# A change to a kernel

A Trainium2 kernel in raw Bass. Each change is traced through the code before it is run; then its result is given, and at the end why.

## The inputs

From the reference program:

~~~python
D_MODEL = 1024
BATCH = 1
SEQ = 256
DEPTH = 2
CTX_LEN = 256
GRID_W = 64
N_EVEN = (DEPTH + 1) // 2
N_ODD = DEPTH // 2
A_GROUPS = 4
A_GROUP_DIM = 128
A_WIDTH = A_GROUPS * A_GROUP_DIM
A_CHUNK = 128
B_HEADS = 4
B_HEAD_DIM = 128
B_WIDTH = B_HEADS * B_HEAD_DIM
B_CONV = 3
GDN_CHUNK = 64
AB_SPLITS = (A_WIDTH, 2 * A_WIDTH, 2 * A_WIDTH + 3 * B_WIDTH, 2 * A_WIDTH + 4 * B_WIDTH,
             2 * A_WIDTH + 4 * B_WIDTH + 2 * B_HEADS)
AB_IN = 2 * A_WIDTH + 4 * B_WIDTH + 4 * B_HEADS
AB_MIX = A_WIDTH + B_WIDTH
C_HEADS = 8
C_NOPE = 128
C_ROPE = 64
C_VDIM = 128
C_Q_LORA = 384
C_KV_LORA = 256
C_IN = C_Q_LORA + C_KV_LORA + C_ROPE
Q_BLOCK = 128
ROPE_THETA = 10000.0
D_FF = 2816
FFN_CONV = 3
EPS = 1e-6
DEPTH_2 = 1
HEAD_DIM = 64
MIX_WIDTH = D_MODEL
N_HEADS_A = (MIX_WIDTH // 2) // HEAD_DIM
N_HEADS_B = (MIX_WIDTH // 2) // HEAD_DIM
D_NOPE = HEAD_DIM
D_ROPE = HEAD_DIM // 2
KV_RANK = 2 * HEAD_DIM
V_DIM = HEAD_DIM
IDX_HEADS = 8
IDX_DIM = HEAD_DIM
TOPK_MAX = 256
def setup_inputs(seed=0):
    out = dict(first_inputs(seed))
    for name, value in second_inputs(seed + 1).items():
        if name != "x":
            out[name + "_2"] = value
    return out
def setup_inputs(seed=0):
    import zlib
    import numpy as np
    out = dict(_drawn_inputs(seed))
    spreads = {}
    factors = {'a_ln_g': 5.429,
     'a_ln_b': 7.828,
     'b_norm_g': 3.759,
     'mla_q_norm_g': 8.0,
     'mla_kv_norm_g': 4.925,
     'kv_norm_g_2': 8.0,
     'norm_cross_g_2': 8.0,
     'norm_mem_g_2': 8.0,
     'norm_mlp_g_2': 9.67,
     'norm_final_g_2': 7.434}
    for name, (base, spread) in spreads.items():
        noise = np.random.default_rng([zlib.crc32(name.encode()), seed]).standard_normal(out[name].shape)
        drawn = base * np.exp(spread * noise) if base else spread * noise
        out[name] = __import__('jax').numpy.asarray(drawn.astype(out[name].dtype))
    for name, factor in factors.items():
        out[name] = (out[name] * factor).astype(out[name].dtype)
    return out
~~~

## The kernel

This version passes the check below. Parts that the changes do not touch are left out, as marked.

~~~python
import math
from contextlib import ExitStack
import concourse.bass as bass
from concourse import mybir
P = 128
D = 1024
KC = D // P
SEQ = 256
T2 = 2 * SEQ
D_FF = 2816
FC = D_FF // P
D_FF_2 = 4096
HEADS = 4
# ... lines 14 to 21 left out
COL_AT = {}
# ... lines 23 to 41 left out
STAGES = [("in0", 25, 25), ("out0", 8, 8), ("up0", 44, 44), ("dn0", 24, 8), ("in1", 6, 6), ("uq", 5, 12), ("ukv_k", 2, 8),
# ... lines 43 to 67 left out
A_FIRST = 16
A_COLS = 8
A_ALL = 96
STREAMED = A_ALL - A_FIRST
MOD_IN, MOD_UP = 24, 2 * FC
# ... lines 73 to 192 left out
    for name, nb, nt in STAGES:
# ... lines 194 to 207 left out
        elif name in ("in2_v", "xv"):
# ... lines 209 to 219 left out
def two_blocks_kernel(nc, x_in, mem_in, a_head, a_stream, cond_rows, w_stream, cols, gdn_tables, late_tables, ident, ws_t, bs_row, ln_rows, w_uk, w_uv, out):
    F32, F32R = mybir.dt.float32, mybir.dt.float32r
    ALU, ACT, AXES = mybir.AluOpType, mybir.ActivationFunctionType, mybir.AxisListType
    ds = bass.ds
    ctx = ExitStack()
    with ctx:
# ... lines 226 to 242 left out
        X = place("x", [P, KC, T2])
        C = place("cols_sb", [P, NCOLS])
# ... lines 245 to 248 left out
        STD = place("std", [P, T2])
        SM = place("small", [P, 72])
# ... lines 251 to 295 left out
        GC = place("g_cum", [P, 4, 2, 8])
# ... lines 297 to 310 left out
        TU = place("inv_u", [P, 4, HEADS, P])
# ... lines 312 to 314 left out
        S = place("state", [P, 2, HEADS, P])
# ... lines 316 to 333 left out
        KR = place("kr", [P, T2])
        MQ = place("mla_q", [P, 12, SEQ])
        KN = place("mla_k", [P, 8, T2])
        VT = place("mla_v", [P, 4, 1024])
# ... lines 338 to 372 left out
        PB = place("probs", [P, 3, T2])
        PT = place("probs_t", [P, 2, 4, P])
# ... lines 375 to 388 left out
        PL = [ctx.enter_context(nc.psum_tensor(f"proj{i}", [P, 512], F32)) for i in range(2)]
        BK = [ctx.enter_context(nc.psum_tensor(f"bank{i}", [P, 512], F32)) for i in range(6)]
# ... lines 391 to 402 left out
        def sem(name):
            return ctx.enter_context(nc.semaphore(name))
# ... lines 405 to 413 left out
        cond_ready, mod_ready, init, m_sum, m_rows, m_acc = map(
            sem, ("cond_ready", "mod_ready", "init", "m_sum", "m_rows", "m_acc"))
        rows_in = [sem(f"rows_in{i}") for i in range(2)]
        n_sq, n_early, n_ss, n_root, n_std, n_bc, n_xn, n_hi, n_lo = map(sem, ("n_sq", "n_early", "n_ss", "n_root", "n_std", "n_bc", "n_xn", "n_hi", "n_lo"))
        conv_mid, conv_done, silu_done, act_done, act_hi, act_lo = map(sem, ("conv_mid", "conv_done", "silu_done", "act_done", "act_hi", "act_lo"))
        dve_step, act_step = sem("dve_step"), sem("act_step")
        names = ("l2_sq l2_ss l2_log g_fac g_rows g_in g_soft g_tr g_tok g_cs g_cum g_exp gb_r gb_d gb_e gb_at gb_ax gb_q gb_k "
                 "gv_t gv_vb gv_k u_zero lv_ct lv_m lv_m1 lv_x lv_u lv_tu uw_ready u_out w_out on_sq on_ss on_root on_std on_bc on_n on_y on_hi y_b "
                 "vt_t vt_out ln_mean ln_sq ln_std ln_r ln_n ln_g ln_v sp_s sp_y sp_hi y_a").split()
        G = {n: sem(n) for n in names}
        sc_w, sc_v, sc_s, sc_state, sc_o, sc_out, sc_sd = ([sem(f"{n}{d}") for d in range(2)] for n in (
            "scan_w", "scan_v", "scan_s", "scan_state", "scan_o", "scan_out", "scan_sd"))
        names = ("rp_m rp_d at_s at_m at_p at_n at_t at_pt at_o at_hi at_y ol_out ol_o ix_l ix_r ix_a km_zero km_done we_t we_ready ct_t ct_out "
                 "ql_m ql_out").split()
        A = {n: sem(n) for n in names}
        class Layer:
# ... lines 430 to 436 stand in the diff
            def __init__(self, name, a0, e0, scale):
                self.name, self.a0, self.e0, self.scale = name, a0, e0, scale
# ... lines 439 to 448 stand in the diff
        QI, KI, WI, LAT_KV, QR, KRP, QB, KB, QN = 0, 4, 5, 6, 7, 9, 10, 14, 18
        ROPE2_TILES = [*range(QI, QI + 4), KI, QR, QR + 1, KRP, *range(QB, QB + 4), *range(KB, KB + 4)]
# ... lines 451 to 455 left out
        def rope_at(m):
            return [i for i, tile_ in enumerate(ROPE2_TILES) if tile_ == m - 2]
# ... lines 458 to 469 left out
        def q_decayed(st, q):
            tl, d = q // 2, q % 2
# ... lines 472 to 478 stand in the diff
            return (SQQ if j < 4 else SQK)[:, j % 4, :]
        def squares(name, k):
# ... lines 481 to 485 left out
            return TMP[:, k, :] if width == T2 else TMP[:, k, LAT]
# ... lines 487 to 490 left out
        HALVES = (slice(0, 64), slice(64, P))
# ... lines 492 to 498 left out
        NSTEP = len(LEVELS)
        block = ctx.enter_context(nc.Block())
        @block.tensor
        def _(pe):
# ... lines 503 to 581 left out
            def rows(st, q):
                tl, d, z = q // 2, q % 2, 4 * st + q
                tt = 2 * st + tl
                if st == 0 and q:
                    pe.wait_ge(G["gb_at"], z)
                    pe.wait_ge(G["gb_e"], 2 * z)
                elif q >= 2:
                    pe.wait_ge(G["gb_at"], z - 1)
# ... lines 590 to 595 left out
            def key_products(st, tl):
                tok = slice(st * SEQ + tl * P, st * SEQ + (tl + 1) * P)
                for h in range(HEADS):
                    mm(bank(2 + 2 * tl, 4, P)[:, h, :], QKV[:, 4 + h, tok], QKV[:, 4 + h, tok], start=True, stop=True)
                    last = mm(bank(3 + 2 * tl, 4, P)[:, h, :], QKV[:, 4 + h, tok], QKV[:, h, tok], start=True, stop=True)
                last.then_inc(G["gb_k"], 1)
# ... lines 602 to 626 stand in the diff
            pe.wait_ge(tile_out, 27)
            def values_keys(st, k):
                if k in TURNS[st]:
                    tl = TURNS[st].index(k)
                    pe.wait_ge(G["gb_e"], 8 * st + 8)
                    tok = slice(st * SEQ + tl * P, st * SEQ + (tl + 1) * P)
# ... lines 633 to 635 left out
                    elif st:
# ... lines 637 to 684 left out
            for st in range(2):
                if st:
                    for d in range(2):
                        pe.wait_ge(sc_state[d], 2)
                        pe.wait_ge(sc_out[d], 2)
                    for q in range(4):
                        rows(1, q)
                        if q < 2:
                            key_products(1, q)
                pe.wait_ge(G["gb_at"], 4 * st + 3)
                pe.wait_ge(G["gb_e"], 14 if st else 8)
                def first_product(k):
                    lev, q = LEVELS[k]
                    b, at = k % 2, NSTEP * st
                    if lev < NLEV - 1:
                        pe.wait_ge(G["lv_ct"], (NSTEP - 4) * st + k + 1)
                    out_ = BK[b][:, 0:4 * 64].rearrange("p (h j) -> p h j", h=HEADS)
                    if lev == 0:
                        if k >= 2:
                            pe.wait_ge(G["lv_tu"], at + k - 1)
                        for h in range(HEADS):
                            for x in HALVES:
                                last = mm(out_[x, h, :], CT[x, b, h, :], ID[x, x], start=True, stop=True)
                    else:
                        pe.wait_ge(G["lv_tu"], at + (k - 1 if k < 6 else k - 3))
# ... lines 710 to 718 left out
                def second_product(k):
                    lev, q = LEVELS[k]
                    b, at = k % 2, NSTEP * st
                    pe.wait_ge(G["lv_m1"], (NSTEP - 4) * st + k - 3)
                    if k >= 6:
                        pe.wait_ge(G["lv_tu"], at + k - 1)
# ... lines 725 to 836 left out
            def project(name, x, width, ready=None, loops=2, beside=None):
                if ready:
                    first_tiles(name, x, width, ready)
                    if beside:
                        norm_sum(beside)
                    for s in (2, 3):
                        tile(B0[name] + s, T0[name] + s, x, width)
                with pe.Fori(1 if ready else 0, loops) as i:
                    for s in range(4):
                        tile(B0[name] + s, T0[name] + s, x, width, 4 * i)
# ... lines 847 to 909 left out
            pe.wait_ge(tile_out, T0["out1"] + 2)
            def attend(ly, scores, values):
# ... lines 912 to 920 stand in the diff
                        for k in range(ly.kt):
                            last = nc.tensor.transpose(BK[2 + p % 2][:, k * P:(k + 1) * P], PB[:, p % 3, k * P:(k + 1) * P], ID[:])
                        last.then_inc(A["at_t"], 1)
                    if a >= 3:
                        p = a - 3
                        pe.wait_ge(A["at_pt"], ly.a0 + p + 1)
# ... lines 927 to 933 stand in the diff
                    for i in range(2):
                        last = scores(ly.pairs[a // 2][i], a % 2, BK[a % 2][:, i * SEQ:i * SEQ + (1 + a % 2) * P])
                    last.then_inc(A["at_s"], 1)
                if 2 <= a < ly.n + 2:
                    p = a - 2
                    nk = 1 + p % 2
                    pe.wait_ge(A["at_n"], ly.a0 + p + 1)
                    for i in range(2):
                        for k in range(nk):
                            at = i * SEQ + k * P
                            last = nc.tensor.transpose(BK[2 + p % 2][:, (i * nk + k) * P:(i * nk + k + 1) * P], PB[:, p % 3, at:at + P], ID[:])
                    last.then_inc(A["at_t"], 1)
                if 3 <= a < ly.n + 3:
                    p = a - 3
                    e, nk = p // 2, 1 + p % 2
                    pe.wait_ge(A["at_pt"], ly.a0 + p + 1)
                    if ly is DSA:
                        if p == 0:
                            pe.wait_ge(A["at_y"], DSA.e0)
                        if p % 2 == 0 and e >= 2:
                            pe.wait_ge(A["ol_out"], e - 1)
                    elif p == 0:
                        pe.wait_ge(A["at_y"], DIL.e0)
# ... lines 957 to 972 stand in the diff
            norm_sum("mix", 1, 0)
            norm_sum("final1", 0, 2)
            pe.wait_ge(n_std, NORM_I["mix"] + 2)
            for c, x in ((10, CTX), (8, LAT)):
                for t in range(2):
                    o = BK[0][:, x.start + t * P:x.start + (t + 1) * P]
                    last = mm(o, STD[:, c + t:c + t + 1].to_broadcast([P, P]), ID[:], start=True, stop=True)
            last.then_inc(n_bc, 2)
            def dil_scores(h, qt, o):
                q, po = slice(qt * P, (qt + 1) * P), 64 * (h % 2)
                return mm(o, PJ[po:po + 64, QB + h // 2, q], PJ[po:po + 64, KB + h // 2, 0:(1 + qt) * P], start=True, stop=True)
            def dil_values(h, qt, pt, nk):
                po, at = 64 * (h % 2), h // 2 % 2 * SEQ + qt * P
# ... lines 986 to 989 left out
            def index_logits(b):
                for c in index_at(b):
                    qt, h = c // 8, c % 8
                    po, w = 64 * (h % 2), (1 + c // 8) * P
                    if c >= 2:
                        pe.wait_ge(A["ix_r"], c - 1)
                    mm(index_bank(c)[:, 0:w], PJ[po:po + 64, QI + h // 2, qt * P:(qt + 1) * P], PJ[po:po + 64, KI, 0:w], start=True, stop=True).then_inc(A["ix_l"], 1)
# ... lines 997 to 1015 left out
            for j in range(SIDE):
# ... lines 1017 to 1023 left out
                if j < 4:
                    if j == 0:
                        pe.wait_ge(uk_in, 32)
                    for h in (2 * j, 2 * j + 1):
                        po = 64 * (h % 2)
# ... lines 1029 to 1045 left out
            def dsa_values(h, qt, pt, nk):
                at = h // 4 * SEQ + qt * P
# ... lines 1048 to 1050 left out
            def dsa_out(pair):
                pe.wait_ge(A["ol_out"], pair + 1)
                po = 64 * (pair % 2)
# ... lines 1054 to 1096 left out
        def _(sp):
# ... lines 1098 to 1159 left out
            for k in range(0, KC, 4):
                sp.wait_ge(n_xn, NORM_X0["final2"] + k + 4)
                sp.dma_start(out[:, k:k + 4, :], X[:, k:k + 4, LAT]).then_inc(out_done, 16)
            sp.wait_ge(out_done, 32)
        @block.gpsimd
        def _(pool):
# ... lines 1166 to 1169 left out
            nc.gpsimd.memset(PROD0[:, 0:1], 0.0).then_inc(m_acc, 1)
            nc.gpsimd.memset(PROD0[:, 1:2], 0.0).then_inc(m_acc, 1)
# ... lines 1172 to 1183 left out
            def decayed(st, q):
                tl, z = q // 2, 4 * st + q
                tok = slice(st * SEQ + tl * P, st * SEQ + (tl + 1) * P)
                pool.wait_ge(G["gb_e"], 2 * z + 2)
                if q % 2:
                    pool.wait_ge(G["gb_q"], z)
                    pool.wait_ge(G["gb_k"], 2 * st + tl + 1)
# ... lines 1191 to 1198 stand in the diff
                    decayed(1, 1)
                for k, (lev, q) in enumerate(LEVELS):
                    b = k % 2
                    if lev == 0:
                        pool.wait_ge(G["gb_at"], 4 * st + q + 1)
# ... lines 1204 to 1207 left out
                        mask = gtab("lev", (NLEV - 1) * (q % 2) + lev, 64).unsqueeze(1).to_broadcast([P, HEADS, 64])
                        nc.gpsimd.tensor_tensor(CT[:, b, :, :], AT[:, q, :, :], mask, ALU.mult).then_inc(G["lv_ct"], 1)
# ... lines 1210 to 1215 stand in the diff
                        pool.dma_start(WS[:], ws_t).then_inc(ws_in, 16)
                    if st == 0 and k == 10:
# ... lines 1218 to 1231 left out
            pool.dma_start(X[:, :, CTX], mem_in).then_inc(mem_ready, 16)
# ... lines 1233 to 1250 left out
        MODF = MOD[:].rearrange("p a b c d -> p (a b c d)")
# ... lines 1252 to 1270 left out
        def _(act):
            f = nc.scalar.activation
            steps = [0]
            def link(ins):
                steps[0] += 1
                ins.then_inc(act_step, 1)
                act.wait_ge(act_step, steps[0])
# ... lines 1278 to 1371 left out
            for t in range(GATES):
# ... lines 1373 to 1375 left out
                f(QKV[:, t, :], C1[:, t % 2, :], ACT.Silu).then_inc(silu_done, 1)
                if t < 8:
                    act.wait_ge(silu_done, t + 1)
                    f(squared(t), QKV[:, t, :], ACT.Square).then_inc(G["l2_sq"], 1)
            act.wait_ge(silu_done, 12)
            def gate_rows():
# ... lines 1382 to 1385 left out
                f(SM[:, 2:3], col("one"), ACT.Copy).then_inc(tile_out, 1)
# ... lines 1387 to 1389 left out
                f(GB[0:8, :], GB[0:8, :], ACT.Ln, bias=C[0:8, COL_AT["one"]:COL_AT["one"] + 1]).then_inc(G["g_in"], 1)
            def prelim_exp(st, q):
                z = 4 * st + q
                act.wait_ge(G["gb_d"], z + 1)
                f(DT[:, z % 2, :, :], DT[:, z % 2, :, :], ACT.Exp).then_inc(G["gb_e"], 1)
                if z >= 2:
                    act.wait_ge(G["gb_q"], z - 1)
                f(ER[:, z % 2, :, :], rows_banks(st, q)[0][:].rearrange("p (a b) -> p a b", a=HEADS), ACT.Exp).then_inc(G["gb_e"], 1)
            for t in range(GATES, 25):
                if t < 24:
                    split(t + 2)
                if t == GATES:
                    gate_rows()
                    act.wait_ge(G["l2_ss"], 8)
                    f(L2[:].rearrange("p t j -> p (t j)"), BK[4][:, 0:32], ACT.Ln, bias=col("eps")).then_inc(G["l2_log"], 1)
                elif t < GATE_AT:
                    done(t)
                    f(UV[:, t - UV_AT, :], PL[t % 2][:], ACT.Gelu).then_inc(tile_out, 1)
# ... lines 1408 to 1414 stand in the diff
                    prelim_exp(0, ROWS_AT[t])
            split(26)
            def values(st, k):
                for tl, at in enumerate(TURNS[st]):
                    if k - at in (1, 2):
                        y, d = 2 * st + tl, k - at - 1
                        act.wait_ge(G["gv_t"], y + 1)
                        for h in range(HEADS):
                            last = f(VB[:, 2 * tl + d, h, :], PL[0][:, h * P:(h + 1) * P], ACT.Identity, scale=GTOK[:, y, 32 + 4 * d + h:33 + 4 * d + h])
                        last.then_inc(G["gv_vb"], 1)
            def spatial_gate(k):
                if k in (10, 12):
                    for t in (k - 10, k - 9):
                        act.wait_ge(G["vt_t"], t + 1)
                        f(UV[:, 4:8, t * P:(t + 1) * P], PL[t % 2][:].rearrange("p (a b) -> p a b", a=4), ACT.Copy, accum_out=SM[:, 50 + t:51 + t]).then_inc(G["vt_out"], 1)
                if k in (14, 15):
                    act.wait_ge(G["ln_mean"], 1)
                    for t in (2 * k - 28, 2 * k - 27):
                        if t:
                            act.wait_ge(G["ln_sq"], t)
                        f(STD[:].rearrange("p (a b) -> p a b", a=4), UV[:, 4:8, t * P:(t + 1) * P], ACT.Square, bias=SM[:, 54 + t:55 + t], accum_out=SM[:, 58 + t:59 + t]).then_inc(G["ln_sq"], 1)
                if k == 16:
                    act.wait_ge(G["ln_sq"], 4)
                    f(SM[:, 58:62], SM[:, 58:62], ACT.Sqrt, scale=1.0 / 512, bias=col("eps")).then_inc(G["ln_std"], 1)
            def out_squares(st):
                f(ONQ[:], QKV[:, 8:12, st * SEQ:(st + 1) * SEQ], ACT.Square).then_inc(G["on_sq"], 1)
            def out_root(st):
                act.wait_ge(G["on_ss"], st + 1)
                f(SM[:, 64:72], OUT_BANKS[st][0][:, 0:8], ACT.Sqrt, scale=1.0 / P, bias=col("eps")).then_inc(G["on_root"], 1)
# ... lines 1444 to 1518 left out
            def project(name, evac, loops=2):
                with act.Fori(0, loops) as i:
                    for s in range(4):
                        split(B0[name] + s + lead(name), 4 * i)
                        evac(s, i)
# ... lines 1524 to 1547 left out
            def walk(name, place_of, beside=None):
                nb, nt = next((b, t) for s, b, t in STAGES if s == name)
                events = [(DONE_BLOCK[B0[name] + b], 0, b) for b in range(nb)] + [(DONE_TILE[T0[name] + t], 1, t) for t in range(nt)]
                for _, is_tile, j in sorted(events):
                    if is_tile:
                        o = place_of(j)
                        done(T0[name] + j)
                        f(o, PL[(T0[name] + j) % 2][:, 0:o.shape[1]], ACT.Copy).then_inc(tile_out, 1)
# ... lines 1556 to 1566 left out
            walk("uq", lambda m: MQ[:, m, :], beside_uq)
            norm_root("mem")
            walk("ukv_k", lambda m: KN[:, m, :], lambda m: norm_high("mem", (m,)))
            walk("ukv_v", lambda m: VT[:, m % 4, m // 4 * 512:(m // 4 + 1) * 512])
            def attend(ly, out_bank, out_chunks):
                for a in range(ly.steps):
                    w = ly.kt * P
                    if a < ly.n:
                        r = a % 3
# ... lines 1576 to 1582 stand in the diff
                        if ly.a0 + p >= 2:
                            act.wait_ge(A["at_o"], ly.a0 + p - 1)
                        f(PT[:, p % 2, 0:ly.kt, :], BK[2 + p % 2][:, 0:w].rearrange("p (k q) -> p k q", k=ly.kt), ACT.Copy).then_inc(A["at_pt"], 1)
                    if a >= ly.lag and (a - ly.lag) % ly.per == 0:
                        e = (a - ly.lag) // ly.per
                        act.wait_ge(A["at_o"], ly.a0 + ly.per * (e + 1))
                        f(out_chunks(HH, e), out_bank(e), ACT.Copy).then_inc(A["at_hi"], 1)
            def pair_step(ly, a, out_bank, out_chunk):
                if a < ly.n:
                    r, w = a % 3, (1 + a % 2) * P
                    act.wait_ge(A["at_m"], ly.a0 + a + 1)
                    act.wait_ge(A["at_t"], ly.a0 + max(0, a - 2))
                    for i in range(2):
                        last = f(PB[:, r, i * SEQ:i * SEQ + w], SX[:, a % 2, i, 0:w], ACT.Exp, bias=SA[:, 1, r, i:i + 1], accum_out=SA[:, 2, r, i:i + 1])
                    last.then_inc(A["at_p"], 1)
                if 2 <= a < ly.n + 2:
                    p = a - 2
                    nk = 1 + p % 2
                    act.wait_ge(A["at_t"], ly.a0 + p + 1)
                    act.wait_ge(A["at_o"], ly.a0 + p - 1)
                    f(PT[:, p % 2, 0:2 * nk, :], BK[2 + p % 2][:, 0:2 * nk * P].rearrange("p (k q) -> p k q", k=2 * nk), ACT.Copy).then_inc(A["at_pt"], 1)
                if ly is DSA and a >= 5 and a % 2 == 1 and (a - 5) // 2 < 4:
                    e = (a - 5) // 2
                    act.wait_ge(A["at_o"], ly.a0 + 2 * e + 2)
# ... lines 1607 to 1609 left out
                if a >= ly.lag and (a - ly.lag) % ly.per == 0:
                    e = (a - ly.lag) // ly.per
                    if ly is DSA:
                        act.wait_ge(A["ol_o"], 2 * e + 2)
# ... lines 1614 to 1620 stand in the diff
            act.wait_ge(n_ss, NORM_I["mix"] + 2)
            for t in range(2):
                last = f(STD[:, t:t + 1], SUMS[t][:, 0:1], ACT.Sqrt, scale=1.0 / D, bias=col("eps"))
            last.then_inc(n_root, 1)
            act.wait_ge(n_std, NORM_I["mix"] + 1)
            f(STD[:, 2:4], STD[:, 16:18], ACT.Sqrt, scale=1.0 / D, bias=col("eps")).then_inc(n_root, 1)
            norm_high("mix")
            for m in range(22):
                split(B0["in2"] + m + lead("in2"))
                done(T0["in2"] + m)
                f(PJ[:, m, :], PL[(T0["in2"] + m) % 2][:, 0:SEQ], ACT.Copy).then_inc(tile_out, 1)
# ... lines 1632 to 1640 left out
            for b in range(4):
# ... lines 1642 to 1644 left out
                if b == 3:
                    for m in range(2):
                        t = T0["in2_v"] + m
                        done(t)
                        f(VBK[:, m, :], PL[t % 2][:], ACT.Copy).then_inc(tile_out, 1)
# ... lines 1650 to 1652 left out
            for j in range(SIDE):
                if j < 8:
                    split(B0["xk"] + j + lead("xk"))
                    done(T0["xk"] + j)
                    f(KCR[:, j, :], PL[(T0["xk"] + j) % 2][:, 0:SEQ], ACT.Copy).then_inc(tile_out, 1)
# ... lines 1658 to 1700 left out
        def _(dve):
            v = nc.vector
            steps = [0]
            def link(ins):
                steps[0] += 1
                ins.then_inc(dve_step, 1)
                dve.wait_ge(dve_step, steps[0])
# ... lines 1708 to 1712 left out
            def modulation(first, n, b=None):
                bias = C[:, COL_AT["ada_b"] + first:COL_AT["ada_b"] + first + n].unsqueeze(2).to_broadcast([P, n, 2])
# ... lines 1715 to 1717 left out
            def gains(layer, which):
                at = COL_AT["norm1" if which == 0 else "norm2"] + KC * layer
# ... lines 1720 to 1726 left out
            def norm(name):
# ... lines 1728 to 1742 left out
                for k in range(nch):
                    src = norm_src(name, k)
                    o = TMP[:, k, 0:width] if name in SPLIT else src
                    if name in MODULATED:
                        for x, s in streams(name):
                            ins = v.scalar_tensor_tensor(o[:, x], src[:, x], GM[:, layer, part // 3, k, s:s + 1], BK[0][:, x], ALU.mult, ALU.mult)
                    else:
                        gain = {"cq": "mla_q", "ckv": "mla_kv"}.get(name, name)
                        ins = v.scalar_tensor_tensor(o, src, col(gain, k), BK[0][:, 0:width], ALU.mult, ALU.mult)
# ... lines 1752 to 1797 left out
            for m in range(A_FIRST - A_COLS):
# ... lines 1799 to 1801 left out
                for s, o in enumerate((PROD0[:], w)):
                    if m and s == 0:
                        dve.wait_ge(m_front, 2 * m - 1)
                    v.scalar_tensor_tensor(o, w, 1.0, CB0[:, s, :], ALU.mult, ALU.mult,
                                           accum_out=MODF[:, 2 * (A_COLS + m) + s:2 * (A_COLS + m) + s + 1]).then_inc(m_front, 1)
# ... lines 1807 to 1817 left out
            def mod_tile(j, cond, products, off=0):
                dve.wait_ge(a_landed[j % 2], 16 * (j // 2 + 1) + 8 * off)
                w = AR[:, j % 2, :]
                for s, o in enumerate((products[:], w)):
                    if s == 0:
                        dve.wait_ge(m_acc, 2 * j + 1 + 2 * off)
                    v.scalar_tensor_tensor(o, w, 1.0, cond[:, s, :], ALU.mult, ALU.mult,
                                           accum_out=MODF[:, ds(2 * (A_FIRST + j) + s + 2 * off, 1)]).then_inc(m_acc, 1)
# ... lines 1826 to 1839 left out
            def triangles(st, q):
# ... lines 1841 to 1845 left out
                link(v.tensor_tensor(dt, dt, rows_banks(st, q)[1][:].rearrange("p (a b) -> p a b", a=HEADS), ALU.mult))
                keys_ = bank(2 + 2 * tl, 4, P)
                for x in HALVES:
                    last = v.tensor_tensor(AT[x, q, :, :], keys_[x, :, x], dt[x, :, x], ALU.mult)
                last.then_inc(G["gb_at"], 1)
                x, y = first_half(q), last_half(q)
                v.tensor_tensor(AX[x, tl, :, :], keys_[x, :, y], dt[x, :, y], ALU.mult).then_inc(G["gb_ax"], 1)
# ... lines 1853 to 1880 stand in the diff
                    v.tensor_tensor(BR, BR, beta, ALU.mult).then_inc(G["g_fac"], 1)
                    dve.wait_ge(gdn_in, 16)
                if t in ROWS_AT:
                    decays(0, ROWS_AT[t])
                    triangles(0, ROWS_AT[t])
                mod_tile(t, CB0, PROD0)
            dve.wait_ge(m_acc, 2 + 2 * MOD_IN)
            link(modulation(A_FIRST, MOD_IN))
# ... lines 1889 to 1900 left out
            def spatial_gate(k):
                if k == 13:
                    dve.wait_ge(G["vt_out"], 4)
                    v.tensor_scalar(SM[:, 54:58], SM[:, 50:54], -1.0 / 512, None, ALU.mult).then_inc(G["ln_mean"], 1)
                if k == 17:
                    dve.wait_ge(G["ln_std"], 1)
                    v.reciprocal(SM[:, 58:62], SM[:, 58:62]).then_inc(G["ln_r"], 1)
                    dve.wait_ge(G["ln_r"], 1)
                    dve.wait_ge(ws_in, 48)
                if 18 <= k < 22:
                    t = k - 18
                    x = UV[:, 4:8, t * P:(t + 1) * P]
                    v.tensor_scalar(x, x, SM[:, 54 + t:55 + t], SM[:, 58 + t:59 + t], ALU.add, ALU.mult).then_inc(G["ln_n"], 1)
# ... lines 1914 to 1937 left out
            for st in range(2):
# ... lines 1939 to 1991 left out
                for k in range(2):
# ... lines 1993 to 1998 left out
                    for d in range(2 if n < 3 else 0):
                        dve.wait_ge(sc_s[d], n + 1)
                        if n:
                            dve.wait_ge(sc_sd[d], n)
                            ins = v.tensor_tensor(S[:, d, :, :], SD[:, d, :, :], bank(2 + d, 4, P), ALU.add)
# ... lines 2004 to 2006 left out
                    for d in range(2):
# ... lines 2008 to 2011 left out
                        ins = v.tensor_copy(o, new) if k == 0 else v.tensor_tensor(o, o, new, ALU.add)
# ... lines 2013 to 2022 left out
            def project(name, width=None, gate=None, loops=2):
                with dve.Fori(0, loops) as i:
                    for s in range(4):
                        if width:
                            add(name, s, gate, width, i, 4)
                        low(B0[name] + s + lead(name), 4 * i)
# ... lines 2029 to 2101 left out
            dve.wait_ge(m_acc, 2 + 2 * (MOD_IN + MOD_UP))
# ... lines 2103 to 2114 left out
            def rotate(tiles, r0, some):
                for i in some:
# ... lines 2117 to 2120 left out
                    link(v.tensor_tensor(x, x, ltab(cos), ALU.mult))
# ... lines 2122 to 2126 left out
            def attend(ly, out_bank, out_chunks):
                for a in range(ly.steps):
                    w = ly.kt * P
# ... lines 2130 to 2136 stand in the diff
                            v.tensor_scalar(SM[:, 20 + r:21 + r], SM[:, 16 + r:17 + r], -ly.scale, None, ALU.mult).then_inc(A["at_m"], 1)
                    if 1 <= a <= ly.n:
                        p = a - 1
                        r = p % 3
                        dve.wait_ge(A["at_p"], ly.a0 + p + 1)
                        link(v.reciprocal(SM[:, 28 + r:29 + r], SM[:, 24 + r:25 + r]))
                        v.tensor_scalar(PB[:, r, 0:w], PB[:, r, 0:w], SM[:, 28 + r:29 + r], None, ALU.mult).then_inc(A["at_n"], 1)
                    if a >= ly.lag and (a - ly.lag) % ly.per == 0:
                        e = (a - ly.lag) // ly.per
                        dve.wait_ge(A["at_hi"], ly.e0 + e + 1)
                        v.tensor_tensor(out_chunks(HL, e), out_bank(e), out_chunks(HH, e), ALU.subtract).then_inc(A["at_y"], 1)
            def pair_step(ly, a, out_bank, out_chunk, mask):
                if a < ly.n:
                    r, w = a % 3, (1 + a % 2) * P
                    sx = SX[:, a % 2, :, 0:w]
                    dve.wait_ge(A["at_s"], ly.a0 + a + 1)
                    link(v.scalar_tensor_tensor(sx, BK[a % 2][:].rearrange("p (i k) -> p i k", i=2)[:, :, 0:w], ly.scale, mask(a % 2)[:, 0:w].unsqueeze(1).to_broadcast([P, 2, w]), ALU.mult, ALU.add))
                    link(v.tensor_reduce(SA[:, 0, r, :], sx, AXES.X, ALU.max))
                    v.tensor_scalar(SA[:, 1, r, :], SA[:, 0, r, :], -1.0, None, ALU.mult).then_inc(A["at_m"], 1)
                if 1 <= a <= ly.n:
                    p = a - 1
                    r, w = p % 3, (1 + p % 2) * P
                    dve.wait_ge(A["at_p"], ly.a0 + p + 1)
                    link(v.reciprocal(SA[:, 3, r, :], SA[:, 2, r, :]))
                    pb = PB[:, r, :].rearrange("p (i k) -> p i k", i=2)[:, :, 0:w]
                    v.tensor_tensor(pb, pb, SA[:, 3, r, :].unsqueeze(2).to_broadcast([P, 2, w]), ALU.mult).then_inc(A["at_n"], 1)
                if a >= ly.lag and (a - ly.lag) % ly.per == 0:
# ... lines 2164 to 2170 stand in the diff
            down(1, SEQ)
            two_norms()
            causal = LTAB[:, LATE_AT["causal"]:LATE_AT["causal"] + 2 * SEQ].rearrange("p (t k) -> p t k", t=2)
            r1 = len(ROPE1)
            for m in range(22):
# ... lines 2176 to 2179 left out
                for k in range(4 * (m - 20), 4 * (m - 20) + 4):
                    x = X[:, k, LAT]
                    v.scalar_tensor_tensor(x, x, col("final1", k), BK[0][:, LAT], ALU.mult, ALU.mult).then_inc(n_xn, 1)
            def index_sum(b):
                for c in index_at(b):
                    qt, h = c // 8, c % 8
# ... lines 2186 to 2191 left out
                    else:
                        ins = v.scalar_tensor_tensor(ix, rl, WE[:, qt, h:h + 1], ix, ALU.mult, ALU.add)
# ... lines 2194 to 2202 left out
            for j in range(SIDE):
                low((B0["xk"] + j if j < 8 else B0["xv"] + j - 8) + lead("xk"))
                index_sum(4 + j)
                if j == TOP_AT[0]:
                    dve.wait_ge(A["ix_a"], 16)
                    for qt in range(2):
                        ins = v.tensor_tensor(IX[:, qt, 0:(1 + qt) * P], IX[:, qt, 0:(1 + qt) * P], causal[:, qt, 0:(1 + qt) * P], ALU.add)
# ... lines 2210 to 2215 left out
                if j == TOP_AT[-1] + 1:
# ... lines 2217 to 2219 left out
                    for qt in range(2):
                        ins = v.tensor_tensor(AM[:, qt, 0:(1 + qt) * P], AM[:, qt, 0:(1 + qt) * P], causal[:, qt, 0:(1 + qt) * P], ALU.add)
# ... lines 2222 to 2296 left out
~~~

## The check

Each version is built for the chip and then run in the instruction-level simulator with its race detector on. The run must end, and the outputs must be finite and agree with the reference within bounds. A version can fail by a data race, a semaphore race, a deadlock, NaN or inf, wrong values, a read of memory that it has not written, or a refusal by the build. The simulator fills memory that was never written with NaN and refuses most reads of bytes that still belong to an earlier tile. The race detector takes semaphore waits and drains, with what follows from them, as order. Queue order serves between TensorE's matmuls and transposes, except in the row-tile case below; on another engine it does not order a compute instruction's write after an earlier compute instruction's read, whatever the distance. It also counts as data races, when nothing orders them, two engines on one PSUM bank and 32-partition quadrant, reads included; two matmuls from different row tiles of one tiling mode into one bank and quadrant; and two Pool instructions in which different Q7 cores both read or both write the same 16 partitions, the cores being counted from each operand's start partition. A wait on an engine's compute instruction covers its earlier compute instructions. Most reads of SBUF or PSUM bytes last written under another tensor's name are refused, padding included.

## Change 1, to the kernel above

~~~diff
--- before.py
+++ after.py
@@ -430,7 +430,7 @@
             def __init__(self, name, heads, key_tiles, per_group, a0, e0, scale):
                 self.name, self.heads, self.kt, self.per, self.a0, self.e0 = name, heads, key_tiles, per_group, a0, e0
                 self.n, self.scale = 2 * heads, scale
-                self.banks = [BK[0], BK[1], PL[0]]
+                self.banks = [BK[0], BK[1], PL[0]] if name == "cross" else [BK[0], BK[1], PL[0], PL[1]]
                 self.lag = per_group + 3
                 self.steps = self.n - per_group + self.lag + 1
         class PairLayer:
@@ -439,10 +439,10 @@
                 self.n, self.per, self.lag = 8, 4, 9 if name == "dsa" else 7
                 self.steps = self.n - self.per + self.lag + 1
                 self.pairs = [(0, 4), (1, 5), (2, 6), (3, 7)] if name == "dsa" else [(0, 2), (1, 3), (4, 6), (5, 7)]
-        MLA = Layer("mla", 8, 4, 2, 0, 0, 192 ** -0.5)
-        DIL = PairLayer("dil", 16, 8, 64 ** -0.5)
-        DSA = PairLayer("dsa", 24, 10, 96 ** -0.5)
-        CRS = Layer("cross", 4, 2, 2, 32, 12, 256 ** -0.5)
+        MLA = Layer("mla", 8, 4, 4, 0, 0, 192 ** -0.5)
+        DIL = PairLayer("dil", 16, 4, 64 ** -0.5)
+        DSA = PairLayer("dsa", 24, 6, 96 ** -0.5)
+        CRS = Layer("cross", 4, 2, 2, 32, 8, 256 ** -0.5)
         LAT = slice(SEQ, T2)
         CTX = slice(0, SEQ)
         ROPE1 = [(MQ[:, 8 + i, :], T0["uq"] + 8 + i, "m") for i in range(4)] + [(KR[:, LAT], T0["in1"] + 5, "m")]
@@ -472,7 +472,7 @@
             at = st * SEQ + tl * P
             return QG0[:, tl, :, :] if d == 0 else QKV[:, 0:HEADS, at:at + P]
         GATES, UV_AT, GATE_AT = 12, 13, 21
-        ROWS_AT = {17: 0, 19: 1, 21: 2, 23: 3}
+        ROWS_AT = {18: 0, 20: 1, 22: 2, 23: 3}
         def rows_banks(st, q):
             return ROWS[0] if st == 0 else ROWS[q % 2]
         def squared(j):
@@ -602,25 +602,26 @@
             for t in range(GATES, 25):
                 tile(t, t, slice(0, T2), T2)
                 if t == 13:
+                    pe.wait_ge(silu_done, 8)
+                    key_products(0, 0)
+                if t == 14:
+                    pe.wait_ge(G["l2_log"], 1)
+                    key_products(0, 1)
+                if t == 15:
                     pe.wait_ge(G["g_soft"], 1)
                     for x in range(4):
                         last = nc.tensor.transpose(BK[0][:, 40 * x:40 * x + 40], GT[0:40, x * P:(x + 1) * P], ID[0:40, 0:40])
                     last.then_inc(G["g_tr"], 1)
-                if t == 14:
+                if t == 16:
                     pe.wait_ge(G["g_tok"], 1)
                     pe.wait_ge(gdn_in, 16)
                     for d in range(2):
-                        o = BK[5][:, 0:64].rearrange("p (t d r) -> p t d r", t=4, d=2)[:, :, d, :]
+                        o = BK[1][:, 0:64].rearrange("p (t d r) -> p t d r", t=4, d=2)[:, :, d, :]
                         g = GTOK[:, :, 4 * d:4 * d + 4]
                         mm(o[:, :, 0:4], gtab("cum", d), g, start=True, stop=True)
                         last = mm(o[:, :, 4:8], ONES[:], g, start=True, stop=True)
                     last.then_inc(G["g_cs"], 1)
-                if t == 15:
-                    pe.wait_ge(silu_done, 8)
-                    key_products(0, 0)
-                if t == 16:
-                    pe.wait_ge(G["g_cum"], 1)
-                    key_products(0, 1)
+                if t == 18:
                     pe.wait_ge(G["g_fac"], 1)
                 if t in ROWS_AT:
                     rows(0, ROWS_AT[t])
@@ -912,9 +913,13 @@
                 nb = len(ly.banks)
                 for a in range(ly.n + 3):
                     if a < ly.n:
-                        if ly.a0 or a >= nb:
+                        if ly is MLA and a % 2 == 0:
+                            if a >= nb:
+                                pe.wait_ge(A["at_p"], a - nb + 2)
+                            scores(a, ly.banks[a % nb:a % nb + 2])
+                        elif ly is not MLA:
                             pe.wait_ge(A["at_p"], ly.a0 + max(0, a - nb + 1))
-                        scores(a // 2, a % 2, ly.banks[a % nb]).then_inc(A["at_s"], 1)
+                            scores(a // 2, a % 2, ly.banks[a % nb]).then_inc(A["at_s"], 1)
                     if 2 <= a < ly.n + 2:
                         p = a - 2
                         pe.wait_ge(A["at_n"], ly.a0 + p + 1)
@@ -927,7 +932,8 @@
                         e = p // ly.per
                         if p % ly.per == 0 and ly.e0 + e >= 2:
                             pe.wait_ge(A["at_y"], ly.e0 + e - 1)
-                        values(p // 2, p % 2, PT[:, p % 2, :, :]).then_inc(A["at_o"], 1)
+                        h, qt = (p // 4 * 2 + p % 2, p // 2 % 2) if ly is MLA else (p // 2, p % 2)
+                        values(h, qt, PT[:, p % 2, :, :]).then_inc(A["at_o"], 1)
             def pair_step(ly, a, scores, values):
                 if a < ly.n:
                     pe.wait_ge(A["at_m"], ly.a0 + max(0, a - 1))
@@ -957,16 +963,20 @@
                     for i in range(2):
                         last = values(ly.pairs[e][i], p % 2, PT[:, p % 2, i * nk:(i + 1) * nk, :], nk)
                     last.then_inc(A["at_o"], 1)
-            def mla_scores(h, qt, o):
-                q, po = slice(qt * P, (qt + 1) * P), 64 * (h % 2)
-                mm(o[:], MQ[:, h, q], KN[:, h, :], start=True, stop=False)
-                return mm(o[:], MQ[po:po + 64, 8 + h // 2, q], KR[po:po + 64, :], start=False, stop=True)
+            def mla_scores(a, banks):
+                h, qt = a // 4 * 2, a // 2 % 2
+                q = slice(qt * P, (qt + 1) * P)
+                for i, o in enumerate(banks):
+                    mm(o[:], MQ[:, h + i, q], KN[:, h + i, :], start=True, stop=False)
+                for i, o in enumerate(banks):
+                    mm(o[:], MQ[HALVES[i], 8 + h // 2, q], KR[HALVES[i], :], start=False, stop=True).then_inc(A["at_s"], 1)
             def mla_values(h, qt, pt):
+                at = h % 2 * SEQ + qt * P
                 for k in range(4):
-                    last = mm(BK[4 + h % 2][:, qt * P:(qt + 1) * P], VT[:, k, h * P:(h + 1) * P], pt[:, k, :], start=(k == 0), stop=(k == 3))
+                    last = mm(BK[4 + h // 2 % 2][:, at:at + P], VT[:, k, h * P:(h + 1) * P], pt[:, k, :], start=(k == 0), stop=(k == 3))
                 return last
             attend(MLA, mla_scores, mla_values)
-            project("out1", LAT, SEQ, lambda k: (A["at_y"], k + 1))
+            project("out1", LAT, SEQ, lambda k: (A["at_y"], k // 2 + 1))
             norm("n2_1")
             up(1, LAT, SEQ)
             down(1, AH1, AL1, SEQ)
@@ -1191,8 +1201,6 @@
                 nc.gpsimd.tensor_tensor(q_decayed(st, q), QKV[:, 0:HEADS, tok], ER[:, z % 2, :, :], ALU.mult).then_inc(G["gb_q"], 1)
             for q in range(4):
                 decayed(0, q)
-            pool.wait_ge(m_acc, 2 + 2 * MOD_IN)
-            nc.gpsimd.memset(TU[:], 0.0).then_inc(G["u_zero"], 1)
             for st in range(2):
                 if st:
                     decayed(1, 0)
@@ -1210,6 +1218,8 @@
                     if st and k in (4, 6):
                         decayed(1, k // 2)
                     if st == 0 and k == 8:
+                        pool.wait_ge(m_acc, 2 + 2 * MOD_IN)
+                        nc.gpsimd.memset(TU[:], 0.0).then_inc(G["u_zero"], 1)
                         pool.wait_ge(G["gb_q"], 4)
                         pool.dma_start(LNR[:], ln_rows.rearrange("p (a b c) -> p a b c", a=2, b=4)).then_inc(ws_in, 16)
                     if st == 0 and k == 9:
@@ -1408,7 +1418,7 @@
                 else:
                     done(t)
                     f(GATE[:, t - GATE_AT, :], PL[t % 2][:], ACT.Silu).then_inc(tile_out, 1)
-                if t == 15:
+                if t == 17:
                     act.wait_ge(G["g_cum"], 1)
                     f(EX[:], EX[:], ACT.Exp).then_inc(G["g_exp"], 1)
                 if t in ROWS_AT:
@@ -1576,7 +1586,7 @@
                         act.wait_ge(A["at_m"], ly.a0 + a + 1)
                         if ly.a0 + a >= 3:
                             act.wait_ge(A["at_t"], ly.a0 + max(0, a - 2))
-                        f(PB[:, r, 0:w], ly.banks[r][:, 0:w], ACT.Exp, scale=STD[:, 10 + a % 2:11 + a % 2] if ly is CRS else ly.scale, bias=SM[:, 20 + r:21 + r], accum_out=SM[:, 24 + r:25 + r]).then_inc(A["at_p"], 1)
+                        f(PB[:, r, 0:w], ly.banks[a % len(ly.banks)][:, 0:w], ACT.Exp, scale=STD[:, 10 + a % 2:11 + a % 2] if ly is CRS else ly.scale, bias=SM[:, 20 + r:21 + r], accum_out=SM[:, 24 + r:25 + r]).then_inc(A["at_p"], 1)
                     if 2 <= a < ly.n + 2:
                         p = a - 2
                         act.wait_ge(A["at_t"], ly.a0 + p + 1)
@@ -1614,7 +1624,7 @@
                     else:
                         act.wait_ge(A["at_o"], ly.a0 + 4 * e + 4)
                     f(out_chunk(HH, e), out_bank(e), ACT.Copy).then_inc(A["at_hi"], 1)
-            attend(MLA, lambda e: BK[4 + e % 2][:, 0:SEQ], lambda h, e: h[:, e, LAT])
+            attend(MLA, lambda e: BK[4 + e % 2][:, 0:512].rearrange("p (c q) -> p c q", c=2), lambda h, e: h[:, 2 * e:2 * e + 2, LAT])
             residuals("out1", 1, "n2_1")
             up(1, AH1, SEQ)
             residuals("dn1", 3, "final1")
@@ -1853,28 +1863,28 @@
             v.memset(GT[:], 0.0).then_inc(G["g_rows"], 1)
             for t in range(GATES, 24):
                 low(t + 2)
-                if t == 13:
+                if t == 14:
                     dve.wait_ge(G["g_in"], 1)
                     link(v.scalar_tensor_tensor(GA[0:8, :], GA[0:8, :], 0.0, GB[0:8, :], ALU.max, ALU.add))
                     v.tensor_scalar(GT[0:8, :], GA[0:8, :], SM[0:8, 4:5], -1.0, ALU.mult, ALU.mult).then_inc(G["g_soft"], 1)
-                if t == 14:
+                if t == 16:
                     dve.wait_ge(G["g_tr"], 1)
                     v.tensor_copy(GTOK[:], BK[0][:, 0:160].rearrange("p (t r) -> p t r", t=4)).then_inc(G["g_tok"], 1)
-                if t == 15:
+                if t == 17:
                     cum, total = GC[:, :, :, 0:4], GC[:, :, :, 4:8]
                     by_q, by_k = (LR[:, :, 4 * i:4 * i + 4].unsqueeze(2).to_broadcast([P, 4, 2, HEADS]) for i in range(2))
                     dve.wait_ge(G["l2_log"], 1)
                     v.tensor_scalar(LR[:, :, 0:4], L2[:, :, 0:4], math.log(P), -0.5, ALU.add, ALU.mult)
                     v.tensor_scalar(LR[:, :, 4:8], L2[:, :, 4:8], -0.5, None, ALU.mult)
                     dve.wait_ge(G["g_cs"], 1)
-                    link(v.tensor_copy(GC[:], BK[5][:, 0:64].rearrange("p (t d r) -> p t d r", t=4, d=2)))
+                    link(v.tensor_copy(GC[:], BK[1][:, 0:64].rearrange("p (t d r) -> p t d r", t=4, d=2)))
                     v.tensor_tensor(RP[:], cum, by_q, ALU.add)
                     link(v.tensor_tensor(CP[:], cum, by_k, ALU.subtract))
                     v.tensor_tensor(BE, cum, by_k, ALU.add)
                     v.tensor_tensor(EK, total, CP[:], ALU.subtract)
                     v.tensor_copy(GE, total)
                     v.tensor_tensor(BR, by_k, by_q, ALU.subtract).then_inc(G["g_cum"], 1)
-                if t == 16:
+                if t == 18:
                     beta = GTOK[:, :, 32:40].rearrange("p t (d h) -> p t d h", d=2)
                     dve.wait_ge(G["g_exp"], 1)
                     v.tensor_tensor(BE, BE, beta, ALU.mult)
@@ -2130,7 +2140,7 @@
                     if a < ly.n:
                         r = a % 3
                         dve.wait_ge(A["at_s"], ly.a0 + a + 1)
-                        link(v.tensor_reduce(SM[:, 16 + r:17 + r], ly.banks[r][:, 0:w], AXES.X, ALU.max))
+                        link(v.tensor_reduce(SM[:, 16 + r:17 + r], ly.banks[a % len(ly.banks)][:, 0:w], AXES.X, ALU.max))
                         if ly is CRS:
                             v.tensor_scalar(SM[:, 20 + r:21 + r], SM[:, 16 + r:17 + r], STD[:, 10 + a % 2:11 + a % 2], -1.0, ALU.mult, ALU.mult).then_inc(A["at_m"], 1)
                         else:
@@ -2164,7 +2174,7 @@
                     e = (a - ly.lag) // ly.per
                     dve.wait_ge(A["at_hi"], ly.e0 + e + 1)
                     v.tensor_tensor(out_chunk(HL, e), out_bank(e), out_chunk(HH, e), ALU.subtract).then_inc(A["at_y"], 1)
-            attend(MLA, lambda e: BK[4 + e % 2][:, 0:SEQ], lambda h, e: h[:, e, LAT])
+            attend(MLA, lambda e: BK[4 + e % 2][:, 0:512].rearrange("p (c q) -> p c q", c=2), lambda h, e: h[:, 2 * e:2 * e + 2, LAT])
             project("out1", SEQ, 8)
             norm("n2_1")
             up(1, AH1, AL1, SEQ)
~~~

### Trace

1. Hunks in order.
   - `Layer.banks`: four score banks (BK0, BK1, PL0, PL1) unless "cross".
   - `MLA` gets per=4; e0 becomes 4 (DIL), 6 (DSA), 8 (CRS).
   - `ROWS_AT` becomes 18, 20, 22, 23.
   - PE gate loop: key products move to t=13 and 14, `g_tr` to 15, `g_cs` to 16 and into BK1, the `g_fac` wait to 18.
   - PE `attend`: MLA scores come in pairs, with a new head order for values.
   - `mla_scores`/`mla_values`: two banks per call; two heads share BK4 or BK5. `out1` waits for `k // 2 + 1`.
   - Pool: the `TU` memset and `u_zero` move to st=0, k=8.
   - ACT: `g_exp` moves to t=17; bank index `a % len(ly.banks)`; MLA output views hold two chunks.
   - DVE: gate steps move to 14, 16, 17, 18; GC reads BK1; same bank index and output view.

2. Event counts. MLA has n=16, lag=7, steps=16-4+7+1=20. Evacuations fall at a=7, 11, 15, 19, so `at_hi` and `at_y` end at 4. DIL (n=8, per=4, lag=7) fires at a=7 and 11, reaching 6. DSA fires at 9 and 13, reaching 8. CRS starts at 8. All three new constants match. `at_s`, `at_p` and `at_o` still total 16, so a0=16, 24, 32 stand.

3. Can a paired score overwrite a bank still being read? At a=4 PE waits `at_p` >= 2 and writes banks 0 and 1, last read by exps 0 and 1. At a=6 it waits for 4 and writes PL0 and PL1, read by exps 2 and 3. At a=14 it waits for 12, which covers exps 10 and 11. The DVE reduce of each precedes its exp through `at_m`. Closed by `pe.wait_ge(A["at_p"], a - nb + 2)`.

4. Is PL1 free at the start, and again after MLA? `pe.wait_ge(tile_out, T0["out1"] + 2)` has the offset of `tile_out, 27` after 25 tiles, so every projection tile is evacuated. At the end PE waits `at_pt` >= 16, and ACT issues that copy at a=17, after exp 15. The project tiles may then write both PL banks.

5. Bank mod 4 against slots mod 3. PB[a%3] is rewritten by exp a after `at_t` >= a-2, meaning transpose a-3 is complete; that transpose followed `at_n`. SM[16+r] and SM[20+r] are rewritten at DVE step a. Step a-1 already waited `at_p` >= a-1, which covers exp a-3 and the `at_m` instruction that read SM[16+r]. SM[28+r] is rewritten after `at_p` >= p+1, whose exp waited `at_t` >= p-2 and so the scale of p-3. Odd a, with no PE wait of its own, is covered the same way.

6. Deadlock in the pairs? PE at a=6 needs exp 3, which needs `at_m` 4 and `at_t` 1. Transpose 0 was issued at a=2, and scores 0 to 5 are out. DVE at a=7 waits `at_hi` 1, which needs `at_o` 4: values p=3, issued at PE a=6. At a=19 it needs `at_o` 16, issued at PE a=18. No cycle.

7. Head order. Scores a=4, 5: h=2, 3 with qt=0; a=6, 7: h=2, 3 with qt=1. Values p=5: h = 1*2+1 = 3, qt=0; p=6: h=2, qt=1. Equal. Output for h=3 goes to BK5 at column 256+128*qt; e=1 reads BK5 as two chunks into chunks 2 and 3. p=8 returns to BK4 after `at_y` >= 1, and p=12 to BK5 after `at_y` >= 2. `k // 2 + 1` gives 1 for k=0, 1 and 4 for k=6, 7.

8. Row tiles. The rope products use partitions 0:64 into the even bank and 64:128 into the odd bank, so no bank receives both row tiles in one mode without a wait. Both heads are in `8 + h // 2` because h is even. Each bank's `start=True` product precedes its own accumulation and nothing else opens a group there. Could the two adjacent `at_s` increments arrive swapped? The Trainium skill's TensorE page says concurrent matmuls complete in program order, so value a+1 means score a.

9. Two heads in one value bank: `start=(k == 0)` of a later group clears bits, not data (the Trainium skill's PSUM page), and the earlier groups there are finished. No sum is lost.

10. Gate loop, banks. Key products for tl=0 follow `silu_done` 8. Those for tl=1 follow `l2_log`, the reader of BK4, and BK5 no longer holds cumulative sums. `g_cs` goes to BK1, read by DVE at t=17 before `g_cum`; `rows(0, 0)` waits `g_fac`, which follows it. `ROWS` is in left-out lines, but any bank it names is written only after that wait. Other earlier readers of BK1, BK2, BK3 and BK5 are also left out; nothing printed shows one pending.

11. Gate loop, waits. PE 15 needs `g_soft` (DVE 14); DVE 16 needs `g_tr` (PE 15); PE 16 needs `g_tok` (DVE 16); DVE 17 needs `g_cs` (PE 16); ACT 17 needs `g_cum` (DVE 17); DVE 18 needs `g_exp` (ACT 17); PE 18 needs `g_fac` (DVE 18). The chain advances. DVE 16 also runs `low(18)` while PE stands after tile 16, the same distance as `low(16)` with PE after tile 14 before. At t=23, PE needs `gb_at` 3 and `gb_e` 6, both from t=22, and ACT needs `gb_q` 2, from Pool `decayed(0, 1)`, whose `gb_k` 1 came at t=13. No cycle.

12. `TU` memset at k=8. Does someone need `u_zero`, or write TU, before then? PE `first_product(2)` waits `lv_tu` >= 1, so steps reach k=8 only if the early levels run. If the `u_zero` wait stood before the first level, Pool might never reach k=8. If TU's diagonal blocks were written earlier without it, the memset would spoil them. The waiting line and the TU writes are left out. The early products have 64-column outputs, consistent with separate storage but not proof. The memset keeps its `m_acc` gate, and `u_zero` still rises once. This stays open; no printed line shows a failure.

13. Weighing. Attention counts, banks, slots and heads all close, and so do the printed gate waits. The riskiest new score access is PL1, closed by the `tile_out` wait on entry and `at_p` a-2 on reuse. The remaining exposure is the moved memset, which would give a deadlock or race if TU is used before k=8. With no printed line leading there, the forecast is a pass.

Verdict before the run: it passes the check (chance of passing: 70 in 100).

### Result

The version failed with a data race.

~~~text
PsumBankConflict: PSUM bank conflict (core 0): PE WRITE(bank1) and the earlier DVE READ(bank1) both use PSUM bank 3, partitions 0-31, and nothing orders them: the earlier instruction is DVE instruction #196 and engine PE is only synchronized with DVE instructions through #194.
Prior Instruction I-11128 : DVE TensorTensor out=[dt.float32@decay_81_set+512:[[1024, 128], [1, 512]]] in=[dt.float32@decay_81_set+512:[[1024, 128], [1, 512]], dt.float32@bank1_set:[[512, 128], [1, 512]]] op=AluOpType.mult  update:S[dve_step]++1
Current Instruction I-996 :  PE Matmult wait:S[lv_ct]>=2 out=[dt.float32@bank1_set:[[512, 64], [1, 64]]] in=[dt.float32@ident_sb_57_set:[[128, 64], [1, 64]], dt.float32@lev_ct_77_set+256:[[512, 64], [1, 64]]] start_tensor_calc=True stop_tensor_calc=True tile_size=(64, 64) tile_position=(0, 0) 
~~~

## Trying a fix

The PE line is `first_product(1)`: it waits `lv_ct` >= 2 and writes bank1. The DVE line, #196, is the `dt` multiply of a `triangles` call with odd q, reading `rows_banks(st, q)[1]`; before the levels that is `triangles(0, 3)`. PE waits only `gb_at` >= 3 and `gb_e` >= 8, which leaves it at #194. Before the change, Pool waited `m_acc` >= 2 + 2 * MOD_IN before any CT product, and DVE raises that count in `mod_tile(23, ...)`, after `triangles(0, 3)`. So `lv_ct` carried the order. Moving this wait with the `TU` memset to k == 8 removed it. A repair must order all four triangles before k=1. A PE wait for `gb_at` 4 would do that, but would leave the late memset, which likely clears or deadlocks early `TU` writes. Restoring both lines before the levels cures both.

~~~diff
--- before.py
+++ after.py
@@ -1202,4 +1202,6 @@
             for q in range(4):
                 decayed(0, q)
+            pool.wait_ge(m_acc, 2 + 2 * MOD_IN)
+            nc.gpsimd.memset(TU[:], 0.0).then_inc(G["u_zero"], 1)
             for st in range(2):
                 if st:
@@ -1219,6 +1221,4 @@
                         decayed(1, k // 2)
                     if st == 0 and k == 8:
-                        pool.wait_ge(m_acc, 2 + 2 * MOD_IN)
-                        nc.gpsimd.memset(TU[:], 0.0).then_inc(G["u_zero"], 1)
                         pool.wait_ge(G["gb_q"], 4)
                         pool.dma_start(LNR[:], ln_rows.rearrange("p (a b c) -> p a b c", a=2, b=4)).then_inc(ws_in, 16)
~~~

Every `lv_ct` increment again follows all DVE reads of the gate loop, so bank1 is free at k=1. `u_zero` still rises once, before any level. DVE's gate loop needs nothing that Pool issues after `decayed(0, 3)`, so the wait closes no cycle. The moved gate steps and paired scores stay. What remains is a second fault, hidden by the first, in left-out users of the banks or of `e0`; the printed counts close. Chance of passing: 84 in 100.

The patched version passed the check.

The pass confirms that Pool's earlier `m_acc` wait cures the race; the patched version was not run on a chip. It orders more than needed: even the k=0 CT product waits for `mod_tile(23, ...)`, so that overlap and the moved memset are given up. A PE wait for `gb_at` 4 at `st == 0` is another place for the missing order. "likely clears or deadlocks early `TU` writes" guesses at left-out lines, and no run shows it, so "cures both" is unproven.

## Why change 1 failed

The rule comes from the check and the Trainium skill's PSUM page: two engines on one bank and quadrant must be ordered, reads included. Before the change PE had that order at second hand, from DVE through Pool's wait to the semaphore of the CT products. PE's own `pe.wait_ge(G["gb_at"], 4 * st + 3)` was already one short for q=3. On a chip an overlap raises `PSUM_COLLISION` and mostly returns wrong read data; how often it would overlap is not run.

The trace in hindsight. Step 12 went wrong. It says "The memset keeps its `m_acc` gate" and asks only about `u_zero` and TU. What else the gate ordered by standing before the level loop was not traced.

Steps 10 and 11 follow the row banks only up to `rows` and test the waits only for deadlock. Neither follows them to their next writer, `first_product`, which writes `BK[b]` after `gb_at` 3, while `triangles(0, 3)` increments `gb_at` to 4. During t=18 to 23 the projections hold both `PL` banks. If `bank(2 + 2 * tl, …)` and `bank(3 + 2 * tl, …)` are `BK[2]` to `BK[5]`, as step 10 assumed, only `BK[0]` and `BK[1]` remain for the rows.

Step 12's open worry about TU before k=8 is not settled by the runs: the first ended at the bank race, and the patched version moves the memset back before the levels.

Step 13 repeats the omission. It says that the printed gate waits close and limits the remaining exposure to a use of TU before k=8.

To carry over. When a wait moves later on one engine, list every increment that engine makes between the old and new positions, and check whether a third engine relied on those increments to be ordered after the awaited engine's reads or writes. Here a Pool wait on `m_acc` stood in for a PE wait on `gb_at` 4.
